# A change to a kernel

A Trainium2 kernel in raw Bass. Each change is traced through the code before it is run; then its result is given, and at the end why.

## The inputs

From the reference program:

~~~python
D_MODEL = 1024
BATCH = 1
SEQ = 512
DEPTH = 1
EPS = 1e-6
A_HEAD_DIM = 64
A_HEADS_PER_GROUP = 4
A_GROUPS = ((128, 1), (512, 4), (2048, 16))
A_HEADS = A_HEADS_PER_GROUP * len(A_GROUPS)
A_WIDTH = A_HEADS * A_HEAD_DIM
A_OUT = A_HEADS_PER_GROUP * A_HEAD_DIM
A_ROT_DIM = A_HEAD_DIM // 4
A_ROPE_THETA = 500000.0
B_HEADS = 8
B_NOPE = 64
B_ROPE = 32
B_QK = B_NOPE + B_ROPE
B_V = 64
B_Q_RANK = 512
B_KV_RANK = 256
B_ROPE_THETA = 10000.0
B_BLOCK = 128
B_OUT = B_HEADS * B_V
D_FF = 4 * D_MODEL
IN_A = 3 * A_WIDTH
IN_B = B_Q_RANK + B_KV_RANK + B_ROPE
IN_G = 2 * D_MODEL
IN_TOTAL = IN_A + IN_B + IN_G
CHUNK = 64
Q_BLOCK = 128
NEG_BIG = -1e30
EXP_CLIP = 60.0
D_MIX = D_MODEL
N_MIXERS = 4
GROUP_W = D_MIX // N_MIXERS
S5_CH = 16
S5_GROUPS = GROUP_W // S5_CH
S5_STATE = 64
S5_DT_MIN = 1e-3
S5_DT_MAX = 1e-1
HG_HEADS = 4
HG_DH = GROUP_W // HG_HEADS
FOX_HEADS = 4
FOX_DH = GROUP_W // FOX_HEADS
ML_HEADS = 4
ML_DH = GROUP_W // ML_HEADS
ML_CONV = 4
F32 = jnp.float32
def setup_inputs(seed=0):
    out = dict(first_inputs(seed))
    for name, value in second_inputs(seed + 1).items():
        if name != "x":
            out[name + "_2"] = value
    return out
def setup_inputs(seed=0):
    import zlib
    import numpy as np
    out = dict(_drawn_inputs(seed))
    spreads = {}
    factors = {'b_gate': 7.981,
     's5_lambda_re_2': 64.0,
     's5_c_re_2': 2.726,
     'mix_gain_2': 5.301,
     'ln_mix_pre_2': 3.481,
     'ln_mix_post_2': 4.694,
     'ln_ffn_pre_2': 4.369,
     'ln_ffn_post_2': 22.994,
     's5_b_re_2': 2.791,
     's5_b_im_2': 2.947,
     's5_c_im_2': 5.696}
    for name, (base, spread) in spreads.items():
        noise = np.random.default_rng([zlib.crc32(name.encode()), seed]).standard_normal(out[name].shape)
        drawn = base * np.exp(spread * noise) if base else spread * noise
        out[name] = jnp.asarray(drawn.astype(out[name].dtype))
    for name, factor in factors.items():
        out[name] = (out[name] * factor).astype(out[name].dtype)
    return out
~~~

## The kernel

This version passes the check below. Parts that the changes do not touch are left out, as marked.

~~~python
from contextlib import ExitStack
import numpy as np
import concourse.bass as bass
from concourse import mybir
ALU = mybir.AluOpType
ACT = mybir.ActivationFunctionType
AX = mybir.AxisListType
F32 = mybir.dt.float32
BF16 = mybir.dt.bfloat16
F32R = mybir.dt.float32r
P = 128
S = 512
# ... lines 13 to 26 left out
SLOTS = 3
# ... lines 28 to 43 left out
        self.sem = sem
# ... lines 45 to 54 left out
def allocate(nc, ctx, d):
    k = Kernel()
    k.nc, k.d = nc, d
    def sb(name, kb, shape, dt=F32):
        return nc.alloc_sbuf_tensor_at(name, shape, dt, offset=int(kb * KB) + k.sb0)
    k.sb0 = (nc.sbuf_base + 63) // 64 * 64
    k.sb = sb
# ... lines 62 to 69 left out
    k.identb = sb("identb", 96.5, [P, P], BF16)
    k.mask_band = sb("mask_band", 96.75, [P, 3 * P], BF16)
# ... lines 72 to 81 left out
    k.pb = [ctx.enter_context(nc.psum_tensor(f"bank{i}", [P, 512], F32)) for i in range(8)]
    k.sems = {}
    def sig(name):
        if name not in k.sems:
            k.sems[name] = Signal(ctx.enter_context(nc.semaphore(name)))
        return k.sems[name]
    k.sig = sig
# ... lines 89 to 109 left out
    before = k.chunks[g - SLOTS].landed if g >= SLOTS else 0
# ... lines 111 to 118 left out
    a, _ = COLS[name]
    return k.cols[:, a + i:a + i + n]
def issue_chunks(k, eng, upto):
    upto = min(upto, len(k.chunks) - 1)
    for g in range(k.issued, upto):
        if g >= SLOTS:
            sem, count = k.freed[g - SLOTS]
            eng.wait_ge(sem, count)
        for p in k.chunks[g].pieces:
            if p.row:
                dst = k.raw[:, g % SLOTS, 0:p.per * p.row].rearrange("p (k w) -> p k w", k=p.per)
                dst = dst[:, :, p.at:p.at + p.src.shape[2]]
            elif p.per > 1:
                n = p.per * p.src.shape[2]
                dst = k.raw[:, g % SLOTS, p.at:p.at + n].rearrange("p (k w) -> p k w", k=p.per)
            else:
                dst = k.raw[:, g % SLOTS, 0:p.src.shape[1]]
            eng.dma_start(dst, p.src).then_inc(k.w_landed[g % SLOTS].sem, 16)
    k.issued = max(k.issued, upto)
def is_apart(k, g):
    return g == len(k.chunks) - 1
def issue_apart(k, eng):
    at = 0
    for p in k.chunks[-1].pieces:
        n = p.src.shape[1]
        eng.dma_start(k.apart_raw[:, at:at + n], p.src).then_inc(k.sig("apart_in").sem, 16)
        at += n
def split_hi(k, act, upto):
    upto = min(upto, len(k.chunks))
    for g in range(k.hi_next, upto):
        n = k.chunks[g].n
        if is_apart(k, g):
            act.wait_ge(k.sig("apart_in").sem, 16 * len(k.chunks[g].pieces))
            k.nc.scalar.copy(k.apart.hi[:, 0:n], k.apart_raw[:, 0:n]).then_inc(k.w_hi.sem, 1)
            continue
        act.wait_ge(k.w_landed[g % SLOTS].sem, k.chunks[g].landed)
        if g >= SLOTS:
            sem, count = k.freed[g - SLOTS]
            act.wait_ge(sem, count)
        k.nc.scalar.copy(k.ring.hi[:, g % SLOTS, 0:n], k.raw[:, g % SLOTS, 0:n]).then_inc(k.w_hi.sem, 1)
    k.hi_next = max(k.hi_next, upto)
def split_lo(k, dve, upto):
    upto = min(upto, len(k.chunks))
    for g in range(k.lo_next, upto):
        n = k.chunks[g].n
        dve.wait_ge(k.w_hi.sem, g + 1)
        if is_apart(k, g):
            k.nc.vector.tensor_tensor(k.apart.lo[:, 0:n], k.apart_raw[:, 0:n], plain(k.apart.hi[:, 0:n]),
                                      ALU.subtract).then_inc(k.w_split.sem, 1)
            continue
        k.nc.vector.tensor_tensor(k.ring.lo[:, g % SLOTS, 0:n], k.raw[:, g % SLOTS, 0:n],
                                  plain(k.ring.hi[:, g % SLOTS, 0:n]), ALU.subtract).then_inc(k.w_split.sem, 1)
    k.lo_next = max(k.lo_next, upto)
def wait_chunk(k, pe, g):
    pe.wait_ge(k.w_split.sem, g + 1)
def slot(k, g, a, b):
    return k.apart[:, a:b] if is_apart(k, g) else k.ring[:, g % SLOTS, a:b]
def products(k, out, pairs, first, last):
    n = 0
    for a, b in pairs:
        for x, y in ((a.hi, b.hi), (a.hi, b.lo), (a.lo, b.hi)):
            mm = k.nc.tensor.matmul(out, x, y, start=first and n == 0, stop=last and n == 3 * len(pairs) - 1)
            n += 1
    return mm
def note_freed(k, steps, done):
    final = {s[0]: i for i, s in enumerate(steps)}
    marks = set()
    for g, i in final.items():
        if steps[i][5]:
            k.freed[g] = (done.sem, done.base + sum(s[5] for s in steps[:i + 1]))
        else:
            k.w_used.base += 1
            k.freed[g] = (k.w_used.sem, k.w_used.base)
            marks.add(i)
    return marks
class Chain:
    def __init__(self, eng, signal):
        self.eng, self.s = eng, signal
    def __call__(self, ins):
        self.s.base += 1
        ins.then_inc(self.s.sem, 1)
        self.eng.wait_ge(self.s.sem, self.s.base)
class Opening:
    def __init__(self, k, at):
        self.k = k
        self.gain = k.sb("op_gain", at[0], [P, D])
        self.xn = k.sb("op_xn", at[1], [P, 2, D])
        self.junk = k.sb("op_junk", at[2], [P, D])
        self.poles_act, self.poles_dve = s5_poles(k)
        self.ms, self.rs, self.half = k.stat[:, 0:2 * T], k.stat[:, 2 * T:3 * T], k.stat[:, 3 * T:3 * T + 1]
        (self.cols_in, self.ident_in, self.spread, self.gained, self.sumsq, self.mean, self.root, self.scaled, self.turned,
         self.high, self.low, self.low_pool) = (k.sig("op_" + n) for n in (
             "cols", "ident", "spread", "gained", "sumsq", "mean", "root", "scaled", "turned", "high", "low", "low_pool"))
    def banks(self, t):
        return [self.k.pb[4 + t % 2 * 2 + c] for c in range(2)]
    def sync(self, sp):
        k, d = self.k, self.k.d
        for t in range(T):
            sp.dma_start(k.h[:, t, :], d["x"][t * P:(t + 1) * P, :]).then_inc(k.x_in[t].sem, 16)
        issue_chunks(k, sp, SLOTS)
        consts = ((k.identb[:, :], "identb"), (k.mask_band[:, :], "mask_band"),
                  (k.mask_d4[:, :], "mask_d4"), (k.mask_d16[:, :], "mask_d16"),
                  (k.mask_row[:, :], "mask_row"), (k.mask_col[:, :], "mask_col"),
                  (k.mask_lev[:, :, :], "mask_lev"), (k.ropeA[:, :, :, :], "ropeA"),
                  (k.ropeB[:, :, :], "ropeB"))
        for dst, name in consts:
            sp.dma_start(dst, d[name]).then_inc(k.c_in.sem, 16)
        sp.wait_ge(k.c_in.sem, 16 * len(consts))
    def turn(self, pe, t):
        k = self.k
        if t >= 2:
            pe.wait_ge(self.low.sem, self.low.base + 2 * (t - 2) + 2)
        pe.wait_ge(self.scaled.sem, self.scaled.base + t + 1)
        for f in range(KD):
            mm = k.nc.tensor.transpose(self.banks(t)[f // 4][:, f % 4 * P:f % 4 * P + P],
                                       self.xn[:, t % 2, f * P:(f + 1) * P], k.ident[:, :])
            if f % 4 == 3:
                mm.then_inc(self.turned.sem, 1)
    def pe(self, pe, t):
        k = self.k
        if t == 0:
            pe.wait_ge(self.cols_in.sem, 16)
            pe.wait_ge(self.ident_in.sem, 16)
            for f in range(KD):
                mm = k.nc.tensor.transpose(k.pb[f // 4][:, f % 4 * P:f % 4 * P + P],
                                           col(k, "mix_pre", f).to_broadcast([P, P]), k.ident[:, :])
                if f % 4 == 3:
                    mm.then_inc(self.spread.sem, 1)
            self.turn(pe, 0)
        if t + 1 < T:
            self.turn(pe, t + 1)
        if t == 0:
            pe.wait_ge(self.gained.sem, 2)
            pe.wait_ge(self.low_pool.sem, 1)
        pe.wait_ge(self.low.sem, self.low.base + 2 * t + 2)
    def act(self, act):
        k, nc = self.k, self.k.nc
        act.dma_start(k.cols[:, :], k.d["cols"]).then_inc(self.cols_in.sem, 16)
        act.dma_start(k.ident[:, :], k.d["ident"]).then_inc(self.ident_in.sem, 16)
        def square(t):
            act.wait_ge(k.x_in[t].sem, 16)
            if t:
                act.wait_ge(self.sumsq.sem, self.sumsq.base + t)
            nc.scalar.activation(self.junk[:, :], k.h[:, t, :], ACT.Square, scale=1.0 / 32,
                                 accum_out=self.ms[:, t:t + 1]).then_inc(self.sumsq.sem, 1)
        def high_part(t):
            for c in range(2):
                act.wait_ge(self.turned.sem, self.turned.base + 2 * t + c + 1)
                nc.scalar.copy(k.xT.hi[:, 4 * c:4 * c + 4, t * P:(t + 1) * P],
                               self.banks(t)[c][:, :].rearrange("p (f e) -> p f e", f=4)).then_inc(self.high.sem, 1)
        square(0)
        for c in range(2):
            act.wait_ge(self.spread.sem, c + 1)
            nc.scalar.copy(self.gain[:, 512 * c:512 * c + 512], k.pb[c][:, :]).then_inc(self.gained.sem, 1)
        square(1)
        split_hi(k, act, 1)
        high_part(0)
        square(2)
        high_part(1)
        square(3)
        split_hi(k, act, 2)
        high_part(2)
        high_part(3)
    def low_half(self, eng, half):
        k, n = self.k, CHUNK // 2
        at = slice(half * n, half * n + n)
        return eng.tensor_tensor(k.ring.lo[:, 0, at], k.raw[:, 0, at], plain(k.ring.hi[:, 0, at]), ALU.subtract)
    def pool(self, pool):
        for t in range(T):
            if t == 2:
                pool.wait_ge(self.k.w_hi.sem, 1)
                self.low_half(self.k.nc.gpsimd, 1).then_inc(self.low_pool.sem, 1)
            pool.wait_ge(self.mean.sem, self.mean.base + t + 1)
            self.k.nc.gpsimd.tensor_tensor(self.rs[:, t:t + 1], self.ms[:, T + t:T + t + 1], self.half,
                                           ALU.pow).then_inc(self.root.sem, 1)
    def dve(self, dve):
        k, v = self.k, self.k.nc.vector
        def mean(t):
            dve.wait_ge(self.sumsq.sem, self.sumsq.base + t + 1)
            v.tensor_scalar(self.ms[:, T + t:T + t + 1], self.ms[:, t:t + 1], EPS, None, ALU.add).then_inc(self.mean.sem, 1)
        def scale(t):
            dve.wait_ge(self.root.sem, self.root.base + t + 1)
            if t >= 2:
                dve.wait_ge(self.turned.sem, self.turned.base + 2 * (t - 1))
            v.scalar_tensor_tensor(out=self.xn[:, t % 2, :], in0=k.h[:, t, :], scalar=self.rs[:, t:t + 1],
                                   in1=self.gain[:, :], op0=ALU.mult, op1=ALU.mult).then_inc(self.scaled.sem, 1)
        def low_part(t):
            for c in range(2):
                dve.wait_ge(self.high.sem, self.high.base + 2 * t + c + 1)
                v.tensor_tensor(k.xT.lo[:, 4 * c:4 * c + 4, t * P:(t + 1) * P],
                                self.banks(t)[c][:, :].rearrange("p (f e) -> p f e", f=4),
                                plain(k.xT.hi[:, 4 * c:4 * c + 4, t * P:(t + 1) * P]),
                                ALU.subtract).then_inc(self.low.sem, 1)
        Chain(dve, k.sig("dve_chain"))(v.memset(self.half, -0.5))
        mean(0)
        dve.wait_ge(self.gained.sem, 2)
        scale(0)
        mean(1)
        scale(1)
        dve.wait_ge(k.w_hi.sem, 1)
        self.low_half(v, 0).then_inc(k.w_split.sem, 1)
        k.lo_next = 1
        low_part(0)
        mean(2)
        scale(2)
        low_part(1)
        mean(3)
        scale(3)
        split_lo(k, dve, 2)
        low_part(2)
        low_part(3)
    def poles(self, who):
        def each(eng, j):
            if j == 13:
                (self.poles_act if who == "act" else self.poles_dve)(eng)
        return each
def stage_norm_T(k, tag, src, width, gain, dst, xn_kb, arrive=None, sync=None):
    nc = k.nc
    kt = width // P
    sq, root, scaled, turned, ev_act, ev_dve = (
        k.sig(n) for n in ("norm_sumsq", "norm_root", "norm_scaled", "norm_turned", "norm_evac_act", "norm_evac_dve"))
    ms, rs, half = k.stat[:, 0:T], k.stat[:, T:2 * T], k.stat[:, 2 * T:3 * T]
    xn = k.sb(f"xn_{tag}", xn_kb, [P, T, width])
    with nc.Block() as block:
        @block.sync
        def _(sp):
            if sync is not None:
                sync(sp)
        @block.scalar
        def _(act):
            for t in range(T):
                if arrive is not None:
                    act.wait_ge(arrive[t].sem, 16)
                nc.scalar.activation(xn[:, t, :], src[:, t, :], ACT.Square,
                                     accum_out=k.stat[:, t:t + 1]).then_inc(sq.sem, 1)
            for f in range(kt):
                act.wait_ge(turned.sem, turned.base + f + 1)
                nc.scalar.mul(dst.hi[:, f, :], k.pb[f % 4][:, :], col(k, gain, f)).then_inc(ev_act.sem, 1)
        @block.gpsimd
        def _(pool):
            pool.wait_ge(root.sem, root.base + 1)
            nc.gpsimd.tensor_tensor(rs, ms, half, ALU.pow).then_inc(root.sem, 1)
        @block.vector
        def _(dve):
            nc.vector.memset(half, -0.5).then_inc(sq.sem, 1)
            dve.wait_ge(sq.sem, sq.base + T + 1)
            nc.vector.tensor_scalar(ms, ms, 1.0 / width, EPS, ALU.mult, ALU.add).then_inc(root.sem, 1)
            dve.wait_ge(root.sem, root.base + 2)
            for t in range(T):
                nc.vector.tensor_scalar(xn[:, t, :], src[:, t, :], rs[:, t:t + 1], None,
                                        ALU.mult).then_inc(scaled.sem, 1)
# ... lines 370 to 395 left out
    for g, j, _, _, _, last in steps:
# ... lines 397 to 401 left out
def stage_gemm(k, steps, evac, owner=None, act_each=None, dve_each=None, dve_tail=None, pool=None,
# ... lines 403 to 421 left out
    with nc.Block() as block:
# ... lines 423 to 437 left out
        def _(pe):
            seen = set()
            for i, (g, j, out, pairs, first, last) in enumerate(steps):
# ... lines 441 to 444 left out
                if g not in seen:
                    seen.add(g)
                    wait_chunk(k, pe, g)
                    if g in needs:
                        sem, count = needs[g] if isinstance(needs[g], tuple) else release[needs[g]]
                        pe.wait_ge(sem, count)
                if first and j >= 8:
                    sem, count = release[j - 8]
                    pe.wait_ge(sem, count)
# ... lines 454 to 578 left out
        for src, width, ms, _ in self.parts:
# ... lines 580 to 589 left out
        for i, (_, width, ms, rs) in enumerate(self.parts):
# ... lines 591 to 635 left out
        g, _, _, pairs, _, _ = self.steps[n]
# ... lines 637 to 679 left out
        for _, _, out, pairs, first, last in self.up:
# ... lines 681 to 686 left out
def stage_attention(k, batches, scale, bufs_kb, sums_kept=False, beside=None, paired=False):
# ... lines 688 to 690 left out
        k.sig(n) for n in ("att_scored", "att_negmax", "att_exp", "att_turned", "att_ptT_act", "att_ptT_dve",
                           "att_mixed", "att_out"))
# ... lines 693 to 706 left out
    with nc.Block() as block:
# ... lines 708 to 714 left out
        def _(pe):
            def scores(i):
# ... lines 717 to 719 left out
                for (c0, c1), parts in zip(b["segs"], b["scores"]):
                    for m, (a, r, lo, hi, *row) in enumerate(parts):
                        at = dict(tile_position=(row[0], 0)) if row else {}
                        mm = nc.tensor.matmul(k.pb[i % 2][:, lo:hi], a, r, start=m == 0,
                                              stop=m == len(parts) - 1, skip_group_check=True, **at)
                mm.then_inc(scored.sem, 1)
            def scores_of_pair(i):
                if i:
                    pe.wait_ge(expd.sem, expd.base + i)
                for c in range(len(batches[i]["segs"])):
                    n = len(batches[i]["scores"][c])
                    for m in range(n):
                        for ii in (i, i + 1):
                            a, r, lo, hi, *row = batches[ii]["scores"][c][m]
                            at = dict(tile_position=(row[0], 0)) if row else {}
                            mm = nc.tensor.matmul(k.pb[ii % 2][:, lo:hi], a, r, start=m == 0, stop=m == n - 1,
                                                  skip_group_check=True, **at)
# ... lines 737 to 747 left out
            def mix(i):
# ... lines 749 to 753 left out
                for n, ((c0, c1), vs) in enumerate(zip(b["segs"], b["values"])):
                    for m, v in enumerate(vs):
                        mm = nc.tensor.matmul(k.pb[4 + i % 2][:, n * DH:(n + 1) * DH],
                                              probsT[:, i % 2, c0 + m * P:c0 + (m + 1) * P], v,
                                              start=m == 0, stop=m == len(vs) - 1, skip_group_check=True)
# ... lines 759 to 916 left out
def stage_latent_attention(k, qT, kT, v, oT, sync, after):
# ... lines 918 to 924 left out
    SCORES, TURNS, OUT = k.pb[4:8], k.pb[0:2], k.pb[2:4]
    first = after[0][0]
    with nc.Block() as block:
# ... lines 928 to 931 left out
        def _(pe):
# ... lines 933 to 945 left out
            def mix(s):
# ... lines 947 to 950 left out
                for u in range(T):
                    for odd in range(2):
                        mm = nc.tensor.matmul(OUT[p % 2][DH * odd:DH * odd + DH, t * P:(t + 1) * P], v[:, u, 2 * p + odd, :],
                                              probsT[:, (2 * s + odd) % 4, u * P:(u + 1) * P], start=u == 0,
                                              stop=u == T - 1, tile_position=(0, DH * odd), skip_group_check=True)
# ... lines 956 to 971 left out
        def _(act):
# ... lines 973 to 983 left out
            def high_part(p):
                act.wait_ge(mixed.sem, mixed.base + T * p + T)
                nc.scalar.copy(oT.hi[:, p, :], OUT[p % 2][:, :]).then_inc(high.sem, 1)
# ... lines 987 to 998 left out
        def _(dve):
# ... lines 1000 to 1010 left out
            def low_part(p):
                dve.wait_ge(high.sem, high.base + p + 1)
                w.tensor_tensor(oT.lo[:, p, :], OUT[p % 2][:, :], plain(oT.hi[:, p, :]), ALU.subtract).then_inc(low.sem, 1)
# ... lines 1014 to 1030 left out
def turned_as(bank, m, form=0):
# ... lines 1032 to 1039 left out
def stage_turn(k, items, before=None, sync=None, norms=None, gates=None, begun=0, pe_tail=None):
# ... lines 1041 to 1045 left out
        both = isinstance(it[2], Split)
# ... lines 1047 to 1050 left out
    with nc.Block() as block:
# ... lines 1052 to 1090 left out
        def _(pe):
# ... lines 1092 to 1096 left out
            for j, (srcs, m, dst, gain, *form) in enumerate(items):
                if j >= 4:
                    sem, count = release[j - 4]
                    pe.wait_ge(sem, count)
# ... lines 1101 to 1151 left out
    def sync(self, sp, after=None):
# ... lines 1153 to 1241 left out
        _, _, out, pairs, _, _ = self.ahead[n]
# ... lines 1243 to 1453 left out
def first_block(k):
# ... lines 1455 to 1497 left out
    for _ in range(8):
# ... lines 1499 to 1517 left out
    for grp, pair, t in [(grp, pair, None) for grp in (1, 2) for pair in range(2)] + [
            (0, pair, t) for pair in range(2) for t in range(T)]:
        for h in (2 * pair, 2 * pair + 1):
            lo = DH * (h % 2)
            q, kk = qkT(grp, h // 2, lo), qkT(grp, 2 + h // 2, lo)
            if grp:
                mask = (k.mask_d4, k.mask_d16)[grp - 1]
                batches.append(dict(
                    segs=[(t * P, (t + 1) * P) for t in range(T)],
                    scores=[[(q[:, t, :], kk[:, t, :], t * P, (t + 1) * P),
                             (k.identb[:, :], mask[:, :], t * P, (t + 1) * P)] for t in range(T)],
                    values=[[v[:, grp, t, h * DH:(h + 1) * DH]] for t in range(T)],
                    out=oA[:, grp, :, h * DH:(h + 1) * DH]))
            else:
# ... lines 1532 to 1534 left out
                batches.append(dict(
                    segs=[(0, w)],
                    scores=[[(q[:, t, :], kk[:, a:b, :], 0, w),
                             (k.identb[:, :], k.mask_band[:, m0:m0 + w], 0, w)]],
# ... lines 1539 to 1548 left out
    for _ in range(2):
# ... lines 1550 to 1588 left out
    after, _, _ = gemm(k, g, 2, 2, feature_tiles(mixAT, range(0, D, P), D), 0)
# ... lines 1590 to 1595 left out
    for _ in range(2):
# ... lines 1597 to 1626 left out
    begun, _, _ = gemm(k, g + 4, KD, 8, feature_tiles(k.xT, (0, P), 2 * P), 0)
# ... lines 1628 to 1665 left out
    begun2, _, _ = gemm(k, g + 4, KD, 8, feature_tiles(k.xT, (0, P), 2 * P), 0, range(4))
# ... lines 1667 to 1684 left out
    stage_gemm(k, steps, evac_ff, lambda j: "both" if tile[j][0] == "up" else "dve", needs=needs,
               pool=s5_powers(k, er, ei, 166), closing=closing, begun=len(begun))
# ... lines 1687 to 1813 left out
    begun, _, _ = gemm(k, g + 4, KD, 8, feature_tiles(k.xT, (0, P), 2 * P), 0)
# ... lines 1815 to 1867 left out
    stage_gemm(k, steps, evac_glu, lambda j: "both" if tile[j][0] == "gate" else "dve", act_each=high_part,
               dve_each=low_part, needs=needs, closing=closing, begun=len(begun))
# ... lines 1870 to 1993 left out
def stage_proj2(k, g):
# ... lines 1995 to 2006 left out
    for name, _, a, b in PROJ2_FEATURES:
# ... lines 2008 to 2046 left out
    with nc.Block() as block:
# ... lines 2048 to 2053 left out
        def _(pe):
# ... lines 2055 to 2066 left out
            def project(*units):
                pe.wait_ge(prod.sem, prod.base + units[-1] + 1)
                for n in units:
                    q = 32 * (n % 4)
                    nc.tensor.matmul(k.pb[6 + n // 4][q:q + 32, :], cT[:, 0, n, :], bufs[n % 3][:, 0, :], start=True,
                                     stop=False, tile_position=(0, q), skip_group_check=True)
                for n in units:
                    q = 32 * (n % 4)
                    nc.tensor.matmul(k.pb[6 + n // 4][q:q + 32, :], cT[:, 2, n, :], ei[:, n, :], start=False,
                                     stop=True, tile_position=(0, q), skip_group_check=True).then_inc(out_done.sem, 1)
# ... lines 2077 to 2188 left out
        def _(pool):
            link = Chain(pool, k.sig("pool_chain"))
            tt = nc.gpsimd.tensor_tensor
            for n in range(8):
# ... lines 2193 to 2201 left out
                if n == 1:
                    rows.fill(pool)
# ... lines 2204 to 2209 left out
class GateRows:
# ... lines 2211 to 2233 left out
    def fill(self, pool):
        pool.wait_ge(self.made.sem, self.made.base + 1)
        for dst in (self.k.f_left, self.k.f_right, self.k.m_row):
            self.k.nc.gpsimd.memset(plain(dst[:, :]), 1.0).then_inc(self.ones.sem, 1)
# ... lines 2238 to 2387 left out
class FoxSide:
# ... lines 2389 to 2398 left out
        head, j, _ = gemm(k, g, KD, 8, token_tiles(lhs, [(0, 256, 0)], 256), 0, (6, 7))
        tail, j, _ = gemm(k, g + 2, KD, 8, feature_tiles(k.xT, (0, P), 2 * P), T, (6, 7))
# ... lines 2401 to 2438 left out
    def pe(self, pe, r):
        k, g = self.k, self.g
        for kind, i, part, parts in self.rounds.get(r, ()):
            if kind == "stat":
# ... lines 2443 to 2445 left out
                for t in range(T):
                    for f in range(2):
                        mm = k.nc.tensor.matmul(k.pb[7][:, t:t + 1], self.sq[:, f, t * P:(t + 1) * P], k.picks[:, 0:1],
                                                start=f == 0, stop=f == 1, skip_group_check=True)
                mm.then_inc(self.stated.sem, 1)
                continue
            if kind == "spread":
                pe.wait_ge(self.root.sem, self.root.base + 1)
                for t in range(T):
                    mm = k.nc.tensor.matmul(k.pb[7][:, t * P:(t + 1) * P], k.fin[3][:, t, 1:2].to_broadcast([P, P]),
                                            k.ident[:, :], start=True, stop=True, skip_group_check=True)
# ... lines 2457 to 2589 left out
def stage_fox(k, g):
    batches = []
    for pair in range(2):
        for t, h in ((t, 2 * pair + i) for t in range(T) for i in range(2)):
# ... lines 2594 to 2596 left out
            batches.append(dict(
                segs=[(0, w)],
                scores=[[(q[:, t * P:w], kk[:, 0:w], 0, w),
                         (k.f_left[32 * h:32 * h + 4, t * P:w], k.f_right[32 * h:32 * h + 4, 0:w], 0, w, 32 * h),
                         (k.identb[:, :], k.mask_row[:, :], t * P, w)]],
# ... lines 2602 to 2606 left out
def stage_recurrent(k, side):
# ... lines 2608 to 2628 left out
    LOGS, QK, OUT = k.pb[4], k.pb[5:7], k.pb[7]
# ... lines 2630 to 2637 left out
    with nc.Block() as block:
# ... lines 2639 to 2661 left out
        def _(dve):
# ... lines 2663 to 2665 left out
                n = halves[i]
                dve.wait_ge(ex.sem, ex.base + i)
                if i >= 2:
                    dve.wait_ge(sc.sem, sc.base + 4 * (i - 1))
                x, zz = cut(X[:, i % 2], n), cut(Z[:, i % 2], n)
                v.tensor_tensor(zz[:, :, 1, :], x[:, :, 1, :], cut(q, n)[:, :, 1, :], ALU.mult)
                v.tensor_tensor(zz[:, :, 0, :], x[:, :, 0, :], cut(kk[:, :, :], n)[:, :, 0, :],
                                ALU.mult).then_inc(zr.sem, 1)
            def select(i, h):
                dve.wait_ge(sc.sem, sc.base + 4 * i + h + 1)
                ps, n = k.pb[h], halves[i]
                rows = lambda x: x.rearrange("p (t s) -> p t s", t=T)
                if i == 0:
                    mask = k.mask_lev[:, 0, :].unsqueeze(1).to_broadcast([P, T, P])
                    x = v.tensor_tensor(rows(acc[:, h, :]), rows(ps[:, :]), mask, ALU.mult)
                elif n <= 64:
                    mask = k.mask_lev[:, i, :].bitcast(mybir.dt.uint16).unsqueeze(1).to_broadcast([P, T, P])
                    x = v.copy_predicated(rows(acc[:, h, :]), mask, rows(ps[:, :]))
                elif n == 128:
                    if h == 0:
                        dve.wait_ge(s5_low.sem, s5_low.base + 1)
                    x = v.tensor_copy(off[0][:, h, :, :], ps[:, 0:256].rearrange("p (c s) -> p c s", c=2))
                else:
                    x = v.tensor_copy(off[1][:, h, :, :], ps[:, :].rearrange("p (c s) -> p c s", c=4))
                x.then_inc(sel.sem, 1)
            def product(n):
                h, u = step_of(n)
                dve.wait_ge(dec.sem, dec.base + n + 1)
                dve.wait_ge(qk.sem, qk.base + n + 1)
                if h == 3 and u == 0:
                    dve.wait_ge(mixed.sem, mixed.base + 1)
                v.tensor_tensor(turned(h, u, u * P, S), decay[:, n % 2, u * P:S], QK[n % 2][:, u * P:S],
                                ALU.mult).then_inc(pp.sem, 1)
            def finish(h):
                dve.wait_ge(mixed.sem, mixed.base + h + 1)
                o = OUT[:, 0:260].rearrange("p (t e) -> p t e", e=65)
                den = o[:, :, 64]
                link(v.tensor_scalar(dn[:, 0, :], den, -1.0, None, ALU.mult))
                link(v.tensor_tensor(dn[:, 0, :], dn[:, 0, :], den, ALU.max))
                link(v.tensor_tensor(dn[:, 0, :], dn[:, 0, :], k.mcol[:, :, h], ALU.max))
                link(v.reciprocal(dn[:, 1, :], dn[:, 0, :]))
                v.tensor_tensor(k.ml_y[:, :, h * DH:(h + 1) * DH], o[:, :, 0:DH],
                                dn[:, 1, :].unsqueeze(2).to_broadcast([P, T, DH]), ALU.mult).then_inc(outd.sem, 1)
            v.memset(v1[:, :, :, DH:DH + 1], 1.0).then_inc(v1_made.sem, 1)
            for i in range(nl):
                if i + 1 < nl and i > 0:
                    operands(i + 1)
                for h in range(4):
                    select(i, h)
                if i == 0:
                    operands(1)
                if i < steps:
                    product(2 * i)
                if i in (4, 5):
                    finish(i - 4)
                if i < steps:
                    product(2 * i + 1)
                if i >= 8:
                    finish(i - 6)
        @block.scalar
        def _(act):
            def decays(n):
                h, u = step_of(n)
                act.wait_ge(dm.sem, dm.base + n + 1)
                if n >= 2:
                    act.wait_ge(pp.sem, pp.base + n - 1)
                nc.scalar.activation(decay[:, n % 2, u * P:S], LOGS[:, u * P:S], ACT.Exp,
                                     bias=k.acol[:, u, h:h + 1]).then_inc(dec.sem, 1)
            for i in range(1, nl):
                act.wait_ge(made.sem, made.base + i)
                nc.scalar.activation(X[:, i % 2], X[:, i % 2], ACT.Exp).then_inc(ex.sem, 1)
                if i == 2:
                    nc.scalar.copy(v1[:, :, :, 0:DH], k.tm[:, 3, :, :].rearrange("p t (h e) -> p t h e", h=4)).then_inc(
                        v1_made.sem, 1)
                if i == 5:
                    end.fox_squares(act, 0)
                    end.fox_squares(act, 1)
                if i - 1 < steps:
                    decays(2 * i - 2)
                    decays(2 * i - 1)
            end.gates(act)
        @block.tensor
        def _(pe):
            def levels(i):
                n = halves[i]
                if n <= 64:
                    blocks = [(t * P, t * P, P, t * P) for t in range(T)]
                elif n == 128:
                    blocks = [(0, 128, P, 0), (256, 384, P, 128)]
                else:
                    blocks = [(0, 256, 256, 0), (128, 256, 256, 256)]
                if i >= 1:
                    pe.wait_ge(zr.sem, zr.base + i)
                for f in range(2):
                    if i >= 1:
                        pe.wait_ge(sel.sem, sel.base + 4 * (i - 1) + 2 * f + 2)
                    for j, (s0, t0, w, c) in enumerate(blocks):
                        for odd in range(2):
                            lo = DH * odd
                            L = kk[lo:lo + DH, f, :] if i == 0 else Z[lo:lo + DH, i % 2, f, :]
                            R = q[lo:lo + DH, f, :] if i == 0 else Z[lo:lo + DH, i % 2, f, :]
                            mm = nc.tensor.matmul(k.pb[2 * f + odd][:, c:c + w], L[:, s0:s0 + P], R[:, t0:t0 + w],
                                                  start=True, stop=True, skip_group_check=True)
                            if j == len(blocks) - 1:
                                mm.then_inc(sc.sem, 1)
            def logs(n):
                h, u = step_of(n)
                c0 = u * P
                if n:
                    pe.wait_ge(dec.sem, dec.base + n)
                nc.tensor.matmul(LOGS[:, c0:S], k.f_right[32 * h:32 * h + 2, 0:P], k.m_row[32 * h:32 * h + 2, c0:S],
                                 start=True, stop=False, tile_position=(32 * h, 0), skip_group_check=True)
                nc.tensor.matmul(LOGS[:, c0:c0 + P], k.identb[:, :], k.mask_col[:, :], start=False,
                                 stop=True, skip_group_check=True).then_inc(dm.sem, 1)
            def scores(s):
                f, u = divmod(s, T)
                c0 = u * P
                if s:
                    pe.wait_ge(pp.sem, pp.base + 2 * s)
                for odd in range(2):
                    lo = DH * odd
                    nc.tensor.matmul(QK[odd][:, c0:S], cv[lo:lo + DH, 2 + f, c0:c0 + P], cv[lo:lo + DH, f, c0:S],
                                     start=True, stop=True).then_inc(qk.sem, 1)
            def mix(h):
                pe.wait_ge(pp.sem, pp.base + 8 * (h // 2) + 8)
                if h == 0:
                    pe.wait_ge(v1_made.sem, v1_made.base + 2)
                else:
                    pe.wait_ge(outd.sem, outd.base + h)
                for t in range(T):
                    for u in range(t + 1):
                        mm = nc.tensor.matmul(OUT[:, t * 65:t * 65 + 65], turned(h, u, t * P, (t + 1) * P),
                                              v1[:, u, h, :], start=u == 0, stop=u == t, skip_group_check=True)
                mm.then_inc(mixed.sem, 1)
            for i in range(nl):
                levels(i)
                if i in (4, 5):
                    mix(i - 4)
                if i < steps:
                    logs(2 * i)
                    scores(i)
                    logs(2 * i + 1)
                if i >= 8:
                    mix(i - 6)
    for s, n in ((made, nl - 1), (ex, nl - 1), (zr, nl - 1), (sc, 4 * nl), (sel, 4 * nl), (dm, 2 * steps),
                 (qk, 2 * steps), (dec, 2 * steps), (pp, 2 * steps), (mixed, 4), (outd, 4), (v1_made, 2)):
        s.base += n
    s5_low.base += 1
    end.close_stage()
    return end
class MixerEnd:
    def __init__(self, k, acc_of):
        self.k = k
        self.acc = k.sb("hg_acc", acc_of, [P, 4, S])
        self.off = k.sb("hg_off", 192, [P, 4, 2, P]), k.sb("hg_off_wide", 196, [P, 4, 4, P])
        self.foxT, self.mlT = k.split("foxT", 104, [P, 2, S], 108), k.split("mlT", 124, [P, 2, S], 128)
        self.hgT = k.split("hgT", 158, [P, 2, S], 163)
        self.hg_sig = k.sb("hg_silu", 172, [P, 2, S])
        self.hg_sq, self.hg_y = k.sb("hg_squares", 112, [P, 2, S]), k.sb("hg_y", 132, [P, 2, S])
        self.junk = k.sb("fox_junk", 167.5, [P, DH])
        self.ml_sq = k.sb("ml_squares", 16, [P, T, 256])
        self.ss, self.rs, self.half, _ = k.fin
        self.hs, self.hr, self.ms, self.mr = (k.sb("fin_" + n, 205.25 + i / 4, [P, T, 4])
                                              for i, n in enumerate(("hg_mean", "hg_root", "ml_mean", "ml_root")))
        (self.fox_sq, self.fox_mean, self.fox_root, self.gated, self.fox_scaled, self.silu) = (
            k.sig("end_" + n) for n in ("fox_squares", "fox_mean", "fox_root", "gates", "fox_scaled", "silu"))
        self.fox_turned, self.fox_hi, self.fox_lo = (k.sig("turn_" + n) for n in ("done", "evac_act", "evac_dve"))
        (self.mixed, self.squared, self.weighed, self.stated, self.mean, self.root, self.spread, self.scaled, self.high,
         self.low) = (k.sig("mix_" + n) for n in (
             "mixed", "squares", "gated", "stat", "mean", "root", "spread", "scaled", "high", "low"))
        (self.ml_squared, self.ml_mean, self.ml_root, self.ml_scaled, self.ml_turned, self.ml_hi, self.ml_lo) = (
            k.sig("norm_" + n) for n in ("sumsq", "mean", "root", "scaled", "turned", "evac_act", "evac_dve"))
    def operand(self, f, t):
        k = self.k
        return (k.s5T, self.foxT, self.mlT, self.hgT)[f // 2][:, f % 2, t * P:(t + 1) * P]
    def heads(self, x):
        return x.rearrange("p t (h e) -> p t h e", e=DH)
    def fox_squares(self, act, half):
        k = self.k
        for t in (2 * half, 2 * half + 1):
            for h in range(4):
                if t or h:
                    act.wait_ge(self.fox_sq.sem, self.fox_sq.base + 4 * t + h)
                k.nc.scalar.activation(self.junk[:, :], k.fox_y[:, t, h * DH:(h + 1) * DH], ACT.Square,
                                       accum_out=self.ss[:, t, h:h + 1]).then_inc(self.fox_sq.sem, 1)
    def fox_pool(self, pool):
        k, g = self.k, self.k.nc.gpsimd
        pool.wait_ge(self.fox_sq.sem, self.fox_sq.base + 16)
        g.tensor_scalar(self.ss[:, :, :], self.ss[:, :, :], 1.0 / DH, EPS, ALU.mult, ALU.add).then_inc(self.fox_mean.sem, 1)
        pool.wait_ge(self.fox_mean.sem, self.fox_mean.base + 1)
        g.tensor_tensor(self.rs[:, :, :], self.ss[:, :, :], self.half[:, :, :], ALU.pow).then_inc(self.fox_root.sem, 1)
        pool.wait_ge(self.fox_root.sem, self.fox_root.base + 1)
        y = self.heads(k.fox_y[:, :, :])
        g.tensor_tensor(y, y, self.rs[:, :, :].unsqueeze(3).to_broadcast([P, T, 4, DH]), ALU.mult).then_inc(
            self.fox_scaled.sem, 1)
        pool.wait_ge(self.gated.sem, self.gated.base + 1)
        g.tensor_tensor(self.hg_sig[:, :, :], self.hg_sig[:, :, :], k.hg_g[:, :, :], ALU.mult).then_inc(self.silu.sem, 1)
    def gates(self, act):
        k = self.k
        k.nc.scalar.activation(self.hg_sig[:, :, :], k.hg_g[:, :, :], ACT.Sigmoid).then_inc(self.gated.sem, 1)
        k.nc.scalar.activation(k.tm[:, 4], k.tm[:, 4], ACT.Sigmoid).then_inc(self.gated.sem, 1)
    def close_stage(self):
        self.fox_sq.base += 16
        self.gated.base += 2
        for s in (self.fox_mean, self.fox_root, self.fox_scaled, self.silu):
            s.base += 1
    def begin(self, pe, free):
        k = self.k
        for f in range(2):
            for t in range(T):
                mm = k.nc.tensor.transpose(free[f][:, t * P:(t + 1) * P], k.fox_y[:, t, f * P:(f + 1) * P], k.ident[:, :])
            mm.then_inc(self.fox_turned.sem, 1)
        at = {(0, 1): (0, 0), (2, 3): (0, 1), (0, 2): (1, 0), (0, 3): (1, 1), (1, 2): (1, 2), (1, 3): (1, 3)}
        for p in range(2):
            for t in range(T):
                for u in range(t + 1):
                    for odd in range(2):
                        h = 2 * p + odd
                        x, c = at.get((u, t), (None, 0))
                        a = self.acc[:, h, t * P:(t + 1) * P] if u == t else self.off[x][:, h, c, :]
                        mm = k.nc.tensor.matmul(free[2 + p][DH * odd:DH * odd + DH, t * P:(t + 1) * P],
                                                k.tm[:, 0, u, h * DH:(h + 1) * DH], a, start=u == 0, stop=u == t,
                                                tile_position=(0, DH * odd), skip_group_check=True)
            mm.then_inc(self.mixed.sem, 1)
    def stat(self, pe, free):
        k = self.k
        pe.wait_ge(self.squared.sem, self.squared.base + 2)
        pe.wait_ge(self.fox_lo.sem, self.fox_lo.base + 1)
        for t in range(T):
            for p in range(2):
                mm = k.nc.tensor.matmul(free[0][:, 4 * t + 2 * p:4 * t + 2 * p + 2], self.hg_sq[:, p, t * P:(t + 1) * P],
                                        k.picks[:, 1:3], start=True, stop=True, skip_group_check=True)
# ... lines 2898 to 2900 left out
    def spread_out(self, pe, free):
# ... lines 2902 to 2904 left out
        for p in range(2):
            for t in range(T):
                for odd in range(2):
                    r = self.hr[:, t, 2 * p + odd:2 * p + odd + 1].to_broadcast([P, DH])
                    mm = k.nc.tensor.matmul(free[2 + p][DH * odd:DH * odd + DH, t * P:(t + 1) * P], r, k.ident[:, :],
                                            start=True, stop=True, tile_position=(0, DH * odd), skip_group_check=True)
# ... lines 2911 to 3029 left out
def constants():
    bf = mybir.dt.np(BF16)
    c = {"ident": np.eye(P, dtype=np.float32), "identb": np.eye(P).astype(bf)}
    q, kk = np.arange(P)[:, None], np.arange(3 * P)[None, :] - P
    c["mask_band"] = np.where(np.abs(q - kk) <= 64, 0.0, NEG).astype(bf)
# ... lines 3035 to 3141 left out
~~~

## The check

Each version is built for the chip and then run in the instruction-level simulator with its race detector on. The run must end, and the outputs must be finite and agree with the reference within bounds. A version can fail by a data race, a semaphore race, a deadlock, NaN or inf, wrong values, a read of memory that it has not written, or a refusal by the build. The simulator fills memory that was never written with NaN and refuses most reads of bytes that still belong to an earlier tile.

## Change 1, to the kernel above

~~~diff
--- before.py
+++ after.py
@@ -2746,8 +2746,14 @@
             end.gates(act)
         @block.tensor
         def _(pe):
+            def fill(count):
+                for _ in range(count):
+                    nc.tensor.matmul(OUT[:, 260:512], k.identb[:, :], k.mask_band[:, 0:252], start=True, stop=True,
+                                     skip_group_check=True)
             def levels(i):
                 n = halves[i]
+                if 2 <= i <= 8:
+                    fill(8 if i == 8 else 4)
                 if n <= 64:
                     blocks = [(t * P, t * P, P, t * P) for t in range(T)]
                 elif n == 128:
@@ -2807,6 +2813,7 @@
                     logs(2 * i + 1)
                 if i >= 8:
                     mix(i - 6)
+            fill(5)
     for s, n in ((made, nl - 1), (ex, nl - 1), (zr, nl - 1), (sc, 4 * nl), (sel, 4 * nl), (dm, 2 * steps),
                  (qk, 2 * steps), (dec, 2 * steps), (pp, 2 * steps), (mixed, 4), (outd, 4), (v1_made, 2)):
         s.base += n
~~~

### Trace

1. The diff, hunk by hunk.
 - Hunk 1a adds `fill(count)`, which issues matmuls into `OUT[:, 260:512]`. `OUT` is `k.pb[7]`. The operands are `k.identb` and `k.mask_band[:, 0:252]`, with `start=True, stop=True` and no semaphore.
 - Hunk 1b calls it at the head of `levels(i)` for i = 2..8, four matmuls each and eight at i = 8.
 - Hunk 2 adds `fill(5)` after the `for i in range(nl)` loop on PE.

2. Shapes and legality. The stationary operand is [128,128] bf16 and the moving one is [128,252] bf16 out of 384 columns. The output is 252 fp32 columns, bytes 1040 to 2048 of one 2 KiB bank, so it stays inside the bank. Both SBUF operands are plain bf16 reads. `identb` is already read in this stage by `logs`. `mask_band` is loaded by `Opening.sync`. Whether a later buffer takes its bytes at 96.75 KB lies in omitted lines, so that stays open and carries no weight.

3. Do the fills damage an accumulation? By the Trainium skill's PSUM page, `start=True` clears the written-bits of the whole bank over the quadrants written, but not the data. In `mix(h)` each `t` group runs u = 0..t contiguously with its own start. A fill comes only before `levels` or after the loop, never between those matmuls. The sums in columns 0:260 keep their values, so the cleared bits hurt nothing. Values are not the trouble.

4. Semaphore counts. `fill` increments nothing and waits on nothing. The totals in the closing `for s, n in (...)` stay right, and no new wait can block.

5. Who else touches bank 7? DVE `finish(h)` waits `mixed.base + h + 1` and then reads `o = OUT[:, 0:260]`. It reads the denominator in two ops and the body in the last one, which increments `outd`. PE respects this only in `mix`: `pe.wait_ge(outd.sem, outd.base + h)` for h > 0. Does some wait also hold the fills behind `finish`?

6. Early trips, i = 2 and 3. No `mix` has run in this stage, since `mix(0)` is at i = 4, and DVE has issued no `finish`. These fills meet no reader among the printed lines. At i = 4 the fill precedes `mix(0)` in PE order, and matmuls complete in program order, so `mixed` = 1 also covers it.

7. Trip i = 5, by hand. PE at i = 4 runs `levels(4)`, `mix(0)` (mixed = 1), `logs(8)` waiting dec ≥ 8, `scores(4)` waiting pp ≥ 8, and `logs(9)` waiting dec ≥ 9. It then enters `levels(5)`, whose first act is `fill(4)`, ahead of `zr` ≥ 5 and `sel` ≥ 18.
 - dec = 9 comes from `decays(8)`, which needs dm ≥ 9 and pp ≥ 7.
 - pp = 8 is `product(7)`, from DVE iteration 3.
 - DVE at i = 4 does `product(8)` and then `finish(0)`. None of PE's waits reaches past `product(7)`, so nothing makes the fill follow `finish(0)`.
 - `finish(0)` waits only for mixed ≥ 1, which does not cover the later fill.
 The PE write of bank 7 and the DVE reads of bank 7 are unordered both ways.

8. Does the column split at 260 save it? The bytes are disjoint. The skill's PSUM page says a TensorE write and a VectorE read on one bank and 32-partition quadrant at once raise the collision error even at disjoint columns, and that readers may then get wrong data. Both accesses cover all 128 partitions of bank 7. The byte split therefore closes nothing, and a semaphore guard by bank would be needed.

9. Remaining places. The fill at i = 6 follows `mix(1)` from i = 5. PE's last waits there are dec ≥ 11 and pp ≥ 10; pp = 10 is `product(9)`, which on DVE follows `finish(0)` but precedes `finish(1)`. The same hole opens against `finish(1)`. The tail `fill(5)` comes right after the last `mix`, while `finish` of that head is released by `mixed` itself. With nl = 10, as `mix(i - 6)` and four heads imply, that is `mix(3)` against `finish(3)`. PE has no wait between them, so both start off the same event.

10. Weighing. Deadlock, changed counts, bounds and lost sums all close. What remains is a PSUM bank conflict: `fill` in `levels(5)`, again at i = 6, and most plainly the closing `fill(5)` against DVE's reads of `OUT[:, 0:260]`. The expected failure is a race report on bank 7. The doubt is whether the detector works by bank or by bytes alone; by bytes alone the printed lines would come through.

Verdict before the run: it fails with a data race (chance of passing: 27 in 100).

### Result

The version failed with a data race.

~~~text
PsumBankConflict: PSUM bank conflict (core 0): DVE READ(bank7) and the earlier PE WRITE(bank7) both use PSUM bank 7, partitions 0-31, and nothing orders them: the earlier instruction is PE instruction #4908 and engine DVE is only synchronized with PE instructions through #4901.
Prior Instruction I-10039 :  PE Matmult out=[dt.float32@bank7_set+260:[[512, 128], [1, 252]]] in=[dt.bfloat16@mask_band_60_set:[[384, 128], [1, 252]], dt.bfloat16@identb_59_set:[[128, 128], [1, 128]]] start_tensor_calc=True stop_tensor_calc=True tile_size=(128, 128) tile_position=(0, 0) 
Current Instruction I-9657 : DVE TensorScalarPtr wait:S[ml_mixed]>=1 out=[dt.float32@ml_den_9523_set:[[12, 128], [1, 4]]] in=[dt.float32@bank7_set+64:[[512, 128], [65, 4]], -1] op0=AluOpType.mult reverse0=False op1=AluOpType.bypass reverse1=False apply_transpose=False is_tensor_scalar_addr=False is_scalar_tensor_tensor=False is_tensor_tensor_scan=False negate_second_output=False  update:S[dve_chain]++1
~~~

## Trying a fix

Step 7 found this fault: `I-10039`, PE #4908, is a `levels(5)` fill and `I-9657` opens `finish(0)`, covered only through #4901. `outd` must hold fills 5 and 6. For step 9's tail, `mix(3)` already waits for `pp` 16, so bank 5 has no reader left.

~~~diff
--- before.py
+++ after.py
@@ -2747,11 +2747,13 @@
         @block.tensor
         def _(pe):
-            def fill(count):
+            def fill(count, out=OUT[:, 260:512]):
                 for _ in range(count):
-                    nc.tensor.matmul(OUT[:, 260:512], k.identb[:, :], k.mask_band[:, 0:252], start=True, stop=True,
+                    nc.tensor.matmul(out, k.identb[:, :], k.mask_band[:, 0:252], start=True, stop=True,
                                      skip_group_check=True)
             def levels(i):
                 n = halves[i]
                 if 2 <= i <= 8:
+                    if i >= 5:
+                        pe.wait_ge(outd.sem, outd.base + min(i - 4, 2))
                     fill(8 if i == 8 else 4)
                 if n <= 64:
@@ -2814,5 +2816,5 @@
                 if i >= 8:
                     mix(i - 6)
-            fill(5)
+            fill(5, QK[0][:, 260:512])
     for s, n in ((made, nl - 1), (ex, nl - 1), (zr, nl - 1), (sc, 4 * nl), (sel, 4 * nl), (dm, 2 * steps),
                  (qk, 2 * steps), (dec, 2 * steps), (pp, 2 * steps), (mixed, 4), (outd, 4), (v1_made, 2)):
~~~

`outd` 1 and 2 put the fills of trips 5 to 8 behind `finish(0)` and `finish(1)`; later finishes wait for a later `mix`. No cycle appears: before trip 5 PE has issued all of trip 4, `levels(4)`, `mix(0)`, `logs(8)` and `scores(4)` included, and before trip 6 all of trip 5, so all that those finishes need from PE. The tail writes bank 5 after all sixteen products. No count changes. The remaining risk is a left-out line that uses bank 5 around the end of the stage. Chance of passing: 90 in 100.

The patched version passed the check.

The run confirms that the patched version passes in the simulator; it was not run on a chip. The patch cures the fault and keeps every fill. It gives up an overlap: the fills of trips 5 and 6, and the `levels` matmuls behind them, now wait for `finish(0)` and `finish(1)`. At trips 7 and 8 the wait adds no order, since `pp` 12 already follows `finish(1)`. The tail's new bank was not tested alone.

## Why change 1 failed

The rule, from the message and the Trainium skill's PSUM page, is that two engines on one bank and quadrant must be ordered, even at disjoint columns. Before the change `mix` alone wrote bank 7 among this stage's printed lines, and its `outd` wait kept every `mix` after `mix(0)` behind the `finish` of the head before; no `finish` precedes `mix(0)`.

A chip is exposed too: the page reports a collision error and wrong data for readers when a matmul write and a VectorE read of one bank and quadrant overlap in time.

The trace in hindsight. The forecast was right. Step 7 decided it and step 8 supplied the bank rule; both hold.

The result settles step 10's doubt: the detector works by bank and partitions, not by bytes alone. Step 2 left the life of `mask_band` to omitted lines. The further conflicts of step 9, with `finish(1)` and `finish(3)`, were not shown by a run of their own; the patched version orders the first by `outd` and moves the tail fills to bank 5.

To carry over. When matmuls are added to a PSUM bank that another engine reads or writes, check that a wait, direct or through a chain, orders each one with every access of that engine to the same bank and 32-partition quadrant, since a column split does not separate them and a guard placed before the existing writer does not cover a matmul issued ahead of that guard.
